# A change to a kernel

A Trainium2 kernel in Tile. Each change is traced through the code before it is run; then its result is given, and at the end why.

## The inputs

From the reference program:

~~~python
D_MODEL = 1024
BATCH = 1
SEQ = 1024
DEPTH = 1
DEC_BATCH = 8
DEC_SEQ = 8
PAST_LEN = 8192
PAGE_SIZE = 128
EPS = 1e-6
POOL_WINDOWS = (2, 4, 8, 16)
N_POOL_GROUPS = len(POOL_WINDOWS)
D_POOL = D_MODEL // 2
POOL_GROUP = D_POOL // N_POOL_GROUPS
POOL_BUF = max(POOL_WINDOWS) - 1
SSM_EXPAND = 2
D_INNER = SSM_EXPAND * D_MODEL
HEAD_DIM = 64
N_HEADS = D_INNER // HEAD_DIM
N_BC_GROUPS = 4
HEADS_PER_GROUP = N_HEADS // N_BC_GROUPS
D_STATE = 128
CONV_W = 4
D_XBC = D_INNER + 2 * N_BC_GROUPS * D_STATE
CHUNK = 128
N_BRANCH = 2
SPLITS = (D_POOL, 2 * D_POOL, 2 * D_POOL + D_INNER, 2 * D_POOL + D_INNER + D_XBC,
          2 * D_POOL + D_INNER + D_XBC + N_HEADS)
IN_COLS = 2 * D_POOL + D_INNER + D_XBC + N_HEADS + N_BRANCH * D_MODEL
kernel_name = "pool_ssd_gated_hybrid_step"
_drawn_inputs = setup_inputs
def setup_inputs(seed: int = 0) -> dict:
    key = jax.random.key(seed)
    ks = jax.random.split(key, 24)
    nrm = lambda k, shape, s: jax.random.normal(k, shape, jnp.float32) * s
    dt0 = jnp.exp(jax.random.uniform(ks[13], (DEPTH, N_HEADS), jnp.float32, np.log(1e-3), np.log(1e-1)))
    return {
        "x_prompt": nrm(ks[0], (BATCH, SEQ, D_MODEL), 1.0),
        "x_sample": nrm(ks[1], (DEC_BATCH, DEC_SEQ, D_MODEL), 1.0),
        "state_pool": nrm(ks[2], (DEPTH, DEC_BATCH, POOL_BUF, D_POOL), 1.0),
        "state_conv": nrm(ks[3], (DEPTH, DEC_BATCH, CONV_W - 1, D_XBC), 1.0),
        "state_ssm": nrm(ks[4], (DEPTH, DEC_BATCH, N_HEADS, HEAD_DIM, D_STATE), 0.5),
        "c_prompt": nrm(ks[5], (BATCH, D_MODEL), 1.0),
        "c_sample": nrm(ks[6], (DEC_BATCH, D_MODEL), 1.0),
        "w_ada": nrm(ks[7], (DEPTH, D_MODEL, 3 * D_MODEL), 0.5 * D_MODEL ** -0.5),
        "b_ada": nrm(ks[8], (DEPTH, 3 * D_MODEL), 0.02),
        "norm_g": 1.0 + nrm(ks[9], (DEPTH, D_MODEL), 0.05),
        "w_in": nrm(ks[10], (DEPTH, D_MODEL, IN_COLS), D_MODEL ** -0.5),
        "conv_w": nrm(ks[11], (DEPTH, CONV_W, D_XBC), CONV_W ** -0.5),
        "conv_b": nrm(ks[12], (DEPTH, D_XBC), 0.02),
        "dt_bias": dt0 + jnp.log(-jnp.expm1(-dt0)),
        "a_log": jnp.log(jax.random.uniform(ks[14], (DEPTH, N_HEADS), jnp.float32, 1.0, 16.0)),
        "d_skip": 1.0 + nrm(ks[15], (DEPTH, N_HEADS), 0.1),
        "ssm_norm_g": 1.0 + nrm(ks[16], (DEPTH, D_INNER), 0.05),
        "pool_w": nrm(ks[17], (DEPTH, N_POOL_GROUPS, POOL_GROUP, POOL_GROUP), POOL_GROUP ** -0.5),
        "pool_scale": 1.0 + nrm(ks[18], (DEPTH, D_POOL), 0.1),
        "w_pool_out": nrm(ks[19], (DEPTH, D_POOL, D_MODEL), D_POOL ** -0.5),
        "w_ssm_out": nrm(ks[20], (DEPTH, D_INNER, D_MODEL), D_INNER ** -0.5),
        "w_o": nrm(ks[21], (DEPTH, D_MODEL, D_MODEL), D_MODEL ** -0.5),
        "final_g": 1.0 + nrm(ks[22], (D_MODEL,), 0.05),
    }
def setup_inputs(seed=0):
    import zlib
    import numpy as np
    out = dict(_drawn_inputs(seed))
    spreads = {}
    factors = {'d_skip': 8.0, 'ssm_norm_g': 7.011, 'pool_scale': 5.987}
    for name, (base, spread) in spreads.items():
        noise = np.random.default_rng([zlib.crc32(name.encode()), seed]).standard_normal(out[name].shape)
        drawn = base * np.exp(spread * noise) if base else spread * noise
        out[name] = __import__('jax').numpy.asarray(drawn.astype(out[name].dtype))
    for name, factor in factors.items():
        out[name] = (out[name] * factor).astype(out[name].dtype)
    return out
~~~

## The kernel

This version passes the check below. Parts that the changes do not touch are left out, as marked.

~~~python
from contextlib import ExitStack
import concourse.bass as bass
import concourse.tile as tile
from concourse import mybir
from concourse.masks import make_identity
from concourse._compat import with_exitstack
F32 = mybir.dt.float32
F32R = mybir.dt.float32r
AF = mybir.ActivationFunctionType
ALU = mybir.AluOpType
PSUM = bass.MemoryType.PSUM
DRAM = bass.MemoryType.DRAM
# ... lines 13 to 15 left out
RAW = 3
TCKW = dict(schedule_with_timeline_sim=True)
P = 128
D = 1024
KT = D // P
SEQ = 1024
NB = 8
NS = 64
T = SEQ + NS
DI = 2048
NH = 32
# ... lines 27 to 37 left out
HF, SB = T // 2, T // 4
FAR = 1e30
@with_exitstack
def tile_pool_ssd_step(
    ctx: ExitStack, tc: tile.TileContext,
    x_prompt, x_sample, state_pool, state_conv, state_ssm, c_prompt, c_sample,
    w_ada, b_ada, norm_g, w_in, conv_w, conv_b, dt_bias, a_log, d_skip, ssm_norm_g,
    pool_w, pool_scale, w_pool_out, w_ssm_out, w_o, final_g,
    y_prompt, y_sample, new_pool_p, new_conv_p, new_ssm_p, new_pool_s, new_conv_s, new_ssm_s,
):
    nc = tc.nc
    uid = [0]
    def nm(s):
        uid[0] += 1
        return f"{s}_{uid[0]}"
# ... lines 53 to 59 left out
    def open_(name, bufs, side="left"):
        cm = tc.tile_pool(name=name, bufs=bufs, side=side, reuse_waits="tile")
        kept.append(cm)
# ... lines 63 to 67 left out
    hs = open_("hs", 3)
    pa = open_("pa", 1)
    right = tc.tile_pool(name="tf", bufs=1, side="right", reuse_waits="tile")
    tfp = right.__enter__()
    def G(shape=(P, T), dt=F32):
        return hp.tile(list(shape), dt, tag="G", name=nm("G"), bufs=8)
    def R(shape=(P, T), dt=F32):
        return hs.tile(list(shape), dt, tag="R", name=nm("R"), bufs=3)
    def Y4(pool, dt=F32R):
        return pool.tile([P, 4, T], dt, tag="Y", name=nm("Y"), bufs=2)
    def PB():
        return psB.tile([P, 512], F32, tag="ps", name=nm("ps"))
    def PA():
        return psA.tile([P, 512], F32, tag="mm", name=nm("mm"))
    def const(shape, name, dt=F32):
        return cp.tile(shape, dt, tag=name, name=name)
    load = nc.sync.dma_start
    store_ = nc.scalar.dma_start
    mm = nc.tensor.matmul
    act = nc.scalar.activation
    V = nc.vector
    ident = const([P, P], "ident")
    make_identity(nc, ident)
    blk = const([NS, NB], "blk")
    nc.gpsimd.memset(blk, 1.0)
    nc.gpsimd.affine_select(blk, blk, [[-8, NB]], ALU.is_ge, 0.0, base=0, channel_multiplier=1)
    nc.gpsimd.affine_select(blk, blk, [[8, NB]], ALU.is_ge, 0.0, base=7, channel_multiplier=-1)
    ones = const([P, P], "ones")
    nc.gpsimd.memset(ones, 1.0)
    eps = const([P, 1], "eps")
    nc.gpsimd.memset(eps, EPS)
    rc = const([P, 15], "rc")
    for t in range(15):
        nc.gpsimd.memset(rc[:, t:t + 1], 1.0 / (t + 1))
# ... lines 102 to 114 stand in the diff
    pscl = vT[:, 40:44]
    def c_turn():
        act(c9, c9, AF.Silu)
        ps = PB()
        for k in range(KT):
            nc.tensor.transpose(ps[:, k * 9:k * 9 + 9], c9[:, k * P:(k + 1) * P], ident[:9, :9])
        V.tensor_copy(scT[:, :, 0:9], ps[:, :72].rearrange("p (k b) -> p k b", b=9))
    def v_turn():
        ps = PB()
        nc.tensor.transpose(ps[:, :44], vb, ident[:44, :44])
        V.tensor_copy(vT, ps[:, :44])
        V.tensor_scalar(vT[:, 8:16], vT[:, 8:16], 1.0, None, ALU.add)
    def split(raw, kept=None, ncols=P, eng=None):
        hi = wp.tile([P, 4, P], F32R, tag="whi", name=nm("whi"), bufs=4)
        lo = wp.tile([P, 4, P], F32R, tag="wlo", name=nm("wlo"), bufs=4)
        ins = act(hi[:, :, :ncols], raw[:, :, :ncols], AF.Copy)
        if kept is not None:
            kept.append(ins.ins)
        (eng or nc.gpsimd).tensor_tensor(lo[:, :, :ncols], raw[:, :, :ncols], hi[:, :, :ncols].bitcast(F32), ALU.subtract)
        return hi, lo
    def raw_(shape=(P, 4, P)):
        return pa.tile(list(shape), F32, tag="raw", name=nm("raw"), bufs=RAW)
    def prep(src, nk):
        out = []
        with tc.high_priority(PRI):
            for k0 in range(0, nk, 4):
                raw = raw_()
                load(raw, src[k0 * P:(k0 + 4) * P, :].rearrange("(k p) c -> p k c", p=P))
                out.append(split(raw))
        return out
    def wcols(c0):
        return lambda: prep(w_in[0, :, c0:c0 + P], KT)
    xr = []
    xbig = [Y4(hs, F32), Y4(hs, F32)]
    ss = const([P, 9], "ss")
    rs = const([P, 9], "rs")
    hh_ = [None] * KT
    hl_ = [None] * KT
    def x_load(i):
        n = P if i < 8 else NS
        xt = R([P, D]) if i == 8 else xbig[i // 4][:, i % 4, :D]
        load(xt[:n], x_prompt[0, i * P:(i + 1) * P, :] if i < 8 else x_sample.rearrange("b t d -> (b t) d"))
        xr.append((xt, n))
    def x_square(i, eng):
        xt, n = xr[i]
        sqj = pa.tile([P, D], F32, tag="rawA", name=nm("sqj"), bufs=3)
        if eng is V:
            V.scalar_tensor_tensor(sqj[:n], xt[:n], 1.0, xt[:n], ALU.mult, ALU.mult, accum_out=ss[:n, i:i + 1])
        else:
            act(sqj[:n], xt[:n], AF.Square, accum_out=ss[:n, i:i + 1])
    def x_root(a, b):
        n = xr[a][1]
        act(rs[:n, a:b], ss[:n, a:b], AF.Sqrt, bias=eps[:n], scale=1.0 / D)
    def x_unit(a, b):
# ... lines 169 to 175 stand in the diff
            tf[k] = tfp.tile([P, T], F32, tag="tf", name=nm("tf"), bufs=8)
        px = PB()
        c = 0
        for i in range((0, *XG)[g3], XG[g3]):
            xt, n = xr[i]
            nc.tensor.transpose(px[:, c:c + n], xt[:n, k * P:(k + 1) * P], ident[:n, :n])
            c += n
        o = BLK[g3][0]
        if eng is not V and k % 2:
            act(tf[k][:, o:o + c], px[:, :c], AF.Copy)
        else:
            V.tensor_copy(tf[k][:, o:o + c], px[:, :c])
    pm, wraw = [None] * 2, {}
    wbig = [Y4(hp, F32), Y4(hp, F32)]
    md = const([P, 16, 9], "md")
    def ada_load(part, k):
        w = wbig[k // 4][:, k % 4, :D] if part == 0 else G((P, D))
        wraw[part, k] = w.rearrange("p (s c) -> p s c", s=2)
        load(wraw[part, k], w_ada[0, k * P:(k + 1) * P, 0:2 * D].rearrange("p (s h c) -> p s h c", s=2, h=2)[:, :, part])
    def ada_mm(part, k):
        if k == 0:
            pm[part] = PB()
        for j in range(4):
            mm(pm[part][32 * j:32 * j + 32, :256], scT[:, k, :], wraw[part, k][:, j // 2, j % 2 * 256:j % 2 * 256 + 256],
               start=(k == 0), stop=(k == KT - 1))
    def ada_end(part):
        mr = pa.tile([P, 256], F32, tag="rawA", name=nm("mr"), bufs=3)
        act(mr, pm[part][:, :256], AF.Copy)
        ps = PB()
        for i in range(2):
            nc.tensor.transpose(ps[:, i * P:(i + 1) * P], mr[:, i * P:(i + 1) * P], ident)
        pv = ps[:, :256].rearrange("p (i j b) -> p j i b", i=2, j=4)
        for s in (1, 0):
            m4 = slice(8 * s + 4 * part, 8 * s + 4 * part + 4)
# ... lines 210 to 219 left out
    def h_make(g3, ks):
# ... lines 221 to 224 left out
        for k in ks:
# ... lines 226 to 236 left out
            if e < w:
                ts_ = t[:, e:w].rearrange("p (b i) -> p b i", i=8)
                V.tensor_tensor(ts_, ts_, sc[:, 1:9].unsqueeze(2).to_broadcast([P, NB, 8]), ALU.mult)
                V.tensor_tensor(ts_, ts_, sh[:, 1:9].unsqueeze(2).to_broadcast([P, NB, 8]), ALU.add)
                act(hi, t, AF.Copy)
# ... lines 242 to 244 left out
    line = [0, {}]
# ... lines 246 to 253 left out
        line[0] = len(traced)
    def gemm(w, rh, rl, nk, done, blocks=GB):
        for _ in gemm_(w, rh, rl, nk, done, blocks):
            pass
    def gemm_(w, rh, rl, nk, done, blocks=GB):
        for o, n in blocks:
            ps = PA()
            for k in range(nk):
                hi, lo = w[k // 4]
                a, b = hi[:, k % 4, :], lo[:, k % 4, :]
                mm(ps[:, :n], a, rh[k][:, o:o + n], start=(k == 0), stop=False)
                mm(ps[:, :n], a, rl[k][:, o:o + n], start=False, stop=False)
                mm(ps[:, :n], b, rh[k][:, o:o + n], start=False, stop=(k == nk - 1))
            with tc.high_priority(PRI):
                done(o, n, ps)
            yield
    dtb = const([P, 2], "dtb")
    Dv = const([P, 16], "Dv")
    cvT = pa.tile([P, 120], F32, tag="cvT", name="cvT")
    def late_loads():
# ... lines 274 to 277 left out
        load(dtb[0:NH, 0:1], dt_bias[0].rearrange("(h o) -> h o", o=1))
# ... lines 279 to 283 left out
        ps = PB()
        nc.tensor.transpose(ps[:, :120], va, ident[:120, :120])
        nc.tensor.transpose(ps[:, 120:136], dx.rearrange("m h r -> m (h r)"), ident[:16, :16])
        V.tensor_copy(cvT, ps[:, :120])
        V.tensor_copy(Dv, ps[:, 120:136])
    def dram(name, shape, dt=F32):
        return dr.tile(list(shape), dt, tag=name, name=name)
    acs_d, E_d, dts_d = dram("acs_d", [9, NH, P]), dram("E_d", [NH, NS]), dram("dts_d", [P, T])
    yp_d = dram("yp", [P, 4, T])
    gs_d = [dram(f"gs{m}", [P, T]) for m in range(8)]
    gp_d = [dram(f"gp{m}", [P, T]) for m in range(8)]
    m1_d = [dram(f"m1{m}", [P, T]) for m in range(8)]
    z_d = [dram(f"z{g}", [P, 4, T]) for g in range(NG)]
    xbc_d = [dram(f"xbc{g}", [P, 6, T]) for g in range(NG)]
    ys_d = [dram(f"ys{g}", [P, 4, NS]) for g in range(NG)]
    wp_d = [dram(f"wp{m}", [P, 2, 4, P]) for m in range(8)]
    ws_d = [[dram(f"ws{g}{m}", [P, 2, 4, P]) for m in range(8)] for g in range(NG)]
    def behind(engine, n=0):
        of = (i for i in reversed(nc.cur_bb.bb.instructions) if i.engine == engine)
# ... lines 303 to 305 left out
    def splits():
# ... lines 307 to 312 left out
        def begin(n):
            raws[n] = gas[0].tile([P, 4, P], F32, tag="pw", name=nm("pw"), bufs=2)
            with tc.issue_after(paced()):
                store_(raws[n], jobs[n][0].rearrange("(k p) c -> p k c", p=P))
        def halve(n):
            raw, gain = raws[n], jobs[n][1]
            hi = gas[0].tile([P, 4, P], F32R, tag="ph", name=nm("ph"), bufs=1)
            with tc.issue_after(paced()):
                if gain is not None:
                    for k in range(4):
                        act(raw[:, k], raw[:, k], AF.Copy, scale=vT[:, gain + k:gain + k + 1])
                act(hi, raw, AF.Copy)
                store_(jobs[n][2][:, 0], hi.bitcast(F32))
            nc.gpsimd.tensor_tensor(raw.bitcast(F32R), raw, hi.bitcast(F32), ALU.subtract)
# ... lines 327 to 329 left out
        at = {}
        for n in range(len(jobs)):
            for f, step in ((end, 5), (begin, 0), (halve, 3)):
                at.setdefault(n * 17 // 5 + step, []).append((f, n))
# ... lines 334 to 340 left out
    def ready(d):
        def ws():
            with tc.high_priority(PRI):
                hi, lo = wtiles()
                load(hi.bitcast(F32), d[:, 0])
                load(lo.bitcast(F32), d[:, 1])
            return [(hi, lo)]
        return ws
    S2, S1, S3 = [None] * 4, [None] * 4, [None] * 4
    def a_part(i, j):
        sl = lambda s: slice(HF * i + SB * s, HF * i + SB * s + SB)
# ... lines 352 to 354 left out
    def s4_part(k, s):
        sl = slice(HF + SB * s, HF + SB * s + SB)
        return hh_[k][:, sl], hl_[k][:, sl]
    def combine():
        L_, R_ = slice(0, HF), slice(HF, T)
        big = []
        def parts(src, hi, lo):
            act(hi, src, AF.Copy)
            V.tensor_tensor(lo, src, hi.bitcast(F32), ALU.subtract)
        def room(lst, k):
            if lst is S1:
                lst[k] = (hs.tile([P, 2, HF], F32R, tag="sq", name="S1", bufs=1) if k == 3 else R((P, 2, HF), F32R))
            else:
                if k == 0:
                    big.append(Y4(hs).rearrange("p k (j n) -> p k j n", j=2))
# ... lines 370 to 375 left out
        for k in range(4):
# ... lines 377 to 381 left out
            act(S2[k][:, 0], a[:, L_], AF.Copy)
# ... lines 383 to 402 left out
    def pair_w(c0, c1, pri, early):
        def run():
            with tc.high_priority(pri):
                raws = []
                for j in range(2):
                    r = pa.tile([P, 4, 2, P], F32, tag="rawA", name=nm("rawA"), bufs=3)
# ... lines 409 to 411 left out
                    else:
                        for t, c in enumerate((c0, c1)):
                            load(r[:, :, t], rows_[:, c:c + P].rearrange("(k p) c -> p k c", p=P))
                    raws.append(r)
            b11, b12, b21, b22 = raws[0][:, :, 0], raws[0][:, :, 1], raws[1][:, :, 0], raws[1][:, :, 1]
            w = []
            def add(x):
                with tc.high_priority(pri):
                    w.append(split(x, highs, eng=V if early else None))
            def diff(dst, x, y, op=ALU.subtract, eng=V):
                with tc.high_priority(pri):
# ... lines 423 to 432 stand in the diff
                add(t2)
                yield
                add(t3)
                yield
                diff(b12, b12, b11)
                add(b12)
                yield
                add(b22)
                yield
            def steps():
                t3, t2 = raw_(), raw_()
                diff(t3, b22, b12)
                yield
                diff(t2, t3, b11, ALU.add)
                add(t2)
                add(t3)
                yield
                diff(b12, b12, b11)
                add(b12)
                add(b21)
                diff(t2, t2, b21, eng=nc.gpsimd)
                add(t2)
                add(b22)
# ... lines 456 to 458 left out
            add(b11)
            prep_q.append(steps())
            return w, prep_q[-1]
        return run
    prep_q = []
    turn = [0]
    def product(w, A, use):
        for s in range(2):
            turn[0] ^= 1
            p = (PA if turn[0] else PB)()[:, :SB]
            for k in range(4):
                hi, lo = w[0][:, k], w[1][:, k]
                ah, al = A(k, s)
                mm(p, hi, ah, start=(k == 0), stop=False)
                mm(p, hi, al, start=False, stop=False)
                mm(p, lo, ah, start=False, stop=(k == 3))
            with tc.high_priority(PRI):
                use(s, p)
    def strassen(w, d0, d1, early=False):
        def tmp(tag):
            return pa.tile([P, 2, SB], F32, tag=tag, name=nm(tag))
# ... lines 480 to 487 left out
        def fourth(s, p):
            out(d1, HF, u3, c2)(s, p)
            add(u2, u2)(s, p)
        s1, u2, u3, c2 = tmp("s1"), tmp("u2"), tmp("u3"), tmp("c2")
        if early:
            def fifth(s, p):
                out(d0, HF, s1, u3, ALU.subtract)(s, u3[:, s])
                out(d1, HF, s1, c2)(s, p)
                add(u2, u2)(s, p)
            product(w[0], a_part(0, 0), lambda s, p: act(s1[:, s], p, AF.Copy))
            yield
            product(w[1], a_part(0, 1), out(d0, 0, s1, c2))
            yield
            product(w[2], a_part(1, 1), lambda s, p: act(u3[:, s], p, AF.Copy))
# ... lines 502 to 510 left out
        product(w[0], a_part(0, 0), lambda s, p: act(s1[:, s], p, AF.Copy))
# ... lines 512 to 523 left out
    def pair(c0, c1, f0, f1, pri=PRI, early=False):
# ... lines 525 to 531 left out
        def run(w):
            w, prep = w
            prep_q.remove(prep)
            for _ in prep:
                pass
            its = [f0, f1]
            for n, _ in enumerate(strassen(w, *[next(it) for it in its])):
                between(n)
                yield
            between(6)
            yield
            for it in its:
                next(it, None)
            later.extend(its)
        get_w = pair_w(c0, c1, pri, early)
        def ws():
            w = get_w()
            for it in (f0, f1):
                next(it)
            return w
        return (ws, opening if early else run)
# ... lines 553 to 561 left out
                step()
            if n in (3, 4, 5) and prep_q:
                next(prep_q[0], None)
            while n == 6 and later:
                step()
    def to_dram(func, dst):
        yield
        def done(o, n, comb, buf):
            s = (o % HF) // SB
            comb(buf[:, s])
            act(buf[:, s], buf[:, s], func)
            if s:
                store_(dst[:, o + n - HF:o + n], buf.rearrange("p s n -> p (s n)"))
        yield done
    def dt_w():
        raw = pa.tile([P, KT, NH], F32, tag="rawA", name="dtw", bufs=3)
        load(raw, w_in[0, :, C_DT:C_DT + NH].rearrange("(k p) c -> p k c", p=P))
        return raw
    def dt_block(w, i):
        o, n = BLK[i]
        ps = PA()
        for kk in range(2):
            for part in (hh_, hl_):
                for r in range(4):
                    k = 4 * kk + r
                    mm(ps[32 * r:32 * r + 32, :n], w[:, k, :], part[k][:, o:o + n].bitcast(F32),
                       start=(kk == 0 and part is hh_), stop=(kk == 1 and part is hl_))
        s = pa.tile([P, HF], F32, tag=("s1", "u2", "u3")[i], name=nm("dts"))
        act(s[:, :n], ps[:, :n], AF.Identity, bias=dtb[:, 0:1])
        store_(dts_d[:, o:o + n], s[:, :n])
    gas = []
    CW_ = SEQ + 3 + 11 * NB
    def GA(shape):
        return gas[0].tile(list(shape), F32, tag="GA", name=nm("GA"), bufs=7)
# ... lines 596 to 598 left out
    def u_unit(gi):
# ... lines 600 to 605 left out
        up = GA([P, CW_])
        us = small([P, NB, 23], "us", 1)
        def done(o, n, comb, buf):
            e = min(o + n, SEQ) - o
            comb(up[:, 15 + o:15 + o + e], 0, e)
            if e < n:
                comb(us[:, :, 15:23], e, n, lambda t: t.rearrange("p (b t) -> p b t", t=8))
        yield done
        V.memset(up[:, 0:15], 0.0)
        ps = PB()
        nc.tensor.transpose(ps[:, :120], stp, ident[:120, :120])
        V.tensor_copy(us[:, :, 0:15], ps[:, :120].rearrange("p (b t) -> p b t", t=15))
        u64 = sm.tile([P, NB, 8], F32, tag="rsm", name=nm("u64"))
        act(u64, us[:, :, 15:23], AF.Copy)
        u15 = sm.tile([P, 27], F32, tag="t27", name=nm("u15"))
        act(u15[:, 0:15], up[:, SEQ:SEQ + 15], AF.Copy)
        yield
        a, av = up, us
        ab = [GA([P, T]) for _ in range(2)]
        for l in range(L):
# ... lines 626 to 628 left out
            bv = small([P, NB, 23], "bv", 2)
# ... lines 630 to 638 left out
        V.tensor_tensor(e[:, :wn - 1], a[:, 15:15 + wn - 1], rc[:, :wn - 1], ALU.mult)
# ... lines 640 to 644 left out
        ps = PB()
        nc.tensor.transpose(ps[:15, :P], u15[:, 0:15], ident)
        nc.tensor.transpose(ps[:NS, P:2 * P], u64.rearrange("p b t -> p (b t)"), ident)
        o15, o64 = [sm.tile([n, P], F32, tag="o27", name=nm("o15")) for n in (15, NS)]
        act(o15, ps[:15, :P], AF.Copy)
        act(o64, ps[:NS, P:2 * P], AF.Copy)
        store_(new_pool_p[0, 0, :, gi * P:(gi + 1) * P], o15)
        store_(new_pool_s[0, :, 7:15, gi * P:(gi + 1) * P], o64)
        y = up[:, :T]
        for o, n in BLK:
            ps = PB()
            mm(ps[:, :n], pwt, d[:, o:o + n], start=True, stop=True)
            act(y[:, o:o + n], ps[:, :n], AF.Copy, scale=pscl[:, gi:gi + 1])
        yp_[gi] = y
        yield 1
    def zp_unit(gi):
        yield
        sz = GA([P, T])
        def done(o, n, comb, buf):
            comb(sz[:, o:o + n])
            act(sz[:, o:o + n], sz[:, o:o + n], AF.Silu)
        yield done
        yield
# ... lines 668 to 673 stand in the diff
        in_line(every, True)
        raws = {}
        def w_load(t, j):
            raws[t, j] = raw_()
            c = C_G + D + t * P
            load(raws[t, j], w_in[0, j * 512:(j + 1) * 512, c:c + P].rearrange("(k p) c -> p k c", p=P))
        w = {}
        def w_split(t, j, eng=None):
            w[t, j] = split(raws[t, j], eng=eng)
        banks = {}
        def products(bi, ks):
            o, n = BLK[bi]
            for t in range(2):
                if (bi, t) not in banks:
                    banks[bi, t] = (PB if (bi, t) in ((1, 1), (2, 0), (2, 1)) else PA)()[:, :n]
            for k in ks:
                for t in range(2):
                    ps = banks[bi, t]
# ... lines 692 to 694 left out
                    mm(ps, a, rh, start=(k == 0), stop=False)
                    mm(ps, b, rh, start=False, stop=False)
                    mm(ps, a, rl, start=False, stop=(k == KT - 1))
        tags = iter(("s1", "u2", "u3", "c2", "s1", "u2"))
        def done(bi, t):
            o, n = BLK[bi]
            buf = pa.tile([P, HF], F32, tag=next(tags), name=nm("g0"))
            act(buf[:, :n], banks[bi, t], AF.Sigmoid)
            store_(gs_d[t][:, o:o + n], buf[:, :n])
        for i in range(9):
            x_load(i)
        for k in range(KT):
            if k == KT - 2:
                w_load(0, 0)
                w_load(1, 0)
            ada_load(0, k)
        for k in range(KT):
            if k == 2:
                w_load(0, 1)
                w_load(1, 1)
            ada_load(1, k)
        late = late_loads()
# ... lines 717 to 722 stand in the diff
        x_square(3, None)
        x_root(2, 4)
        for k in range(4):
            x_turn(0, k, V)
        x_unit(2, 4)
        x_square(4, None)
        x_root(4, 5)
        for k in range(4, 8):
# ... lines 731 to 741 stand in the diff
        for k in range(4, 8):
# ... lines 743 to 764 stand in the diff
        ada_mm(1, 1)
        w_split(0, 1, V)
        w_split(1, 1, V)
        products(1, range(4))
        h_make(2, range(4))
# ... lines 770 to 795 stand in the diff
                next(wst)
            if n < 5:
                next(sums)
        run(wz, hook)
        in_line(every)
    def conv_unit(mc, dst):
        stc = sm.tile([24, P], F32, tag="stc", name=nm("stc"), bufs=4)
        load(stc, state_conv[0, :, :, mc * P:(mc + 1) * P].rearrange("b t c -> (b t) c"))
        yield
        rp = GA([P, CW_])
        seg = rp[:, SEQ + 3:CW_].rearrange("p (b t) -> p b t", t=11)
        V.memset(rp[:, 0:3], 0.0)
        ps = PB()
        nc.tensor.transpose(ps[:, :24], stc, ident[:24, :24])
        act(seg[:, :, 0:3], ps[:, :24].rearrange("p (b t) -> p b t", t=3), AF.Copy)
        def done(o, n, comb, buf):
            e = min(o + n, SEQ) - o
            comb(rp[:, 3 + o:3 + o + e], 0, e)
            if e < n:
                comb(seg[:, :, 3:11], e, n, lambda t: t.rearrange("p (b t) -> p b t", t=8))
        yield done
        t27 = sm.tile([P, 27], F32, tag="t27", name=nm("t27"))
        act(t27[:, 0:24].rearrange("p (s t) -> p s t", t=3),
            rp[:, SEQ:SEQ + 88].rearrange("p (s t) -> p s t", t=11)[:, :, 0:3], AF.Copy)
        act(t27[:, 24:27], rp[:, SEQ + 88:SEQ + 91], AF.Copy)
        n = CW_ - 3
        d = GA([P, CW_])
# ... lines 823 to 827 left out
            if k < 3:
                yield 1
        s64 = sm.tile([P, NB, 8], F32, tag="rsm", name=nm("s64"))
        act(d[:, :SEQ], d[:, :SEQ], AF.Silu)
        act(s64, d[:, SEQ + 3:CW_].rearrange("p (b t) -> p b t", t=11)[:, :, 0:8], AF.Silu)
        store_(dst[:, :SEQ], d[:, :SEQ])
        store_(dst[:, SEQ:], s64.rearrange("p b t -> p (b t)"))
        ps = PB()
        nc.tensor.transpose(ps[:27, :P], t27, ident)
        o27 = sm.tile([27, P], F32, tag="o27", name=nm("o27"))
        act(o27, ps[:27, :P], AF.Copy)
# ... lines 839 to 874 stand in the diff
        nc.gpsimd.affine_select(mask, mask, [[1, P]], ALU.is_ge, 0.0, base=0, channel_multiplier=-1)
        nc.gpsimd.memset(maskS, 1.0)
        nc.gpsimd.affine_select(maskS, maskS, [[8, NB], [1, 8]], ALU.is_ge, 0.0, base=0, channel_multiplier=-1)
        nc.gpsimd.affine_select(maskS, maskS, [[-8, NB], [0, 8]], ALU.is_ge, 0.0, base=0, channel_multiplier=1)
        nc.gpsimd.tensor_copy(blkS.rearrange("p (b i) -> p b i", i=8), blk.unsqueeze(2).to_broadcast([NS, NB, 8]))
        for rr in range(3):
            nc.gpsimd.tensor_copy(blk3[32 * rr:32 * rr + 32], blk[:32, 0:4])
        F = 9 * NH
        s0 = sp.tile([P, 8 * P], F32, tag="dec", name="s0", bufs=2)
        s1 = sp.tile([P, NS], F32, tag="bt", name="s1", bufs=2)
        load(s0, dts_d[:, :SEQ])
        load(s1, dts_d[:, SEQ:])
        A = sp.tile([P, NH], F32, tag="A", name="A", bufs=1)
        load(A, a_log[0].partition_broadcast(P))
# ... lines 889 to 894 left out
        for c0 in (0, 4, 8):
            ps = PB()
# ... lines 897 to 899 left out
            for c in cs:
                n = P if c < 8 else NS
                nc.tensor.transpose(ps[:n, (c - c0) * P:(c - c0 + 1) * P], s0[:, c * P:c * P + n] if c < 8 else s1, ident)
            V.tensor_reduce(x[:, c0 * NH:(c0 + len(cs)) * NH].rearrange("p (c h) -> p c h", h=NH),
                            ps[:, :len(cs) * P].rearrange("p (c r h) -> p c h r", r=4, h=NH),
# ... lines 905 to 918 left out
        for kk in (15, 13, 11, 9, 7, 5, 3):
            V.scalar_tensor_tensor(p, p, 1.0 / kk, s2, ALU.add, ALU.mult)
            if kk in (11, 5):
# ... lines 922 to 926 left out
        V.tensor_tensor(a.rearrange("p (c h) -> p c h", h=NH), dtT,
                        A.unsqueeze(1).to_broadcast([P, 9, NH]), ALU.mult)
# ... lines 929 to 932 left out
        pa_ = PB()
        mm(pa_[:, :256], mask, a[:, :256], start=True, stop=True)
        mm(pa_[:NS, 256:F], maskS.rearrange("p b i -> p (b i)"), a[:NS, 256:F], start=True, stop=True)
        pt = PB()
        mm(pt[:, :256], ones, a[:, :256], start=True, stop=True)
        mm(pt[:NS, 256:F], blkS, a[:NS, 256:F], start=True, stop=True)
        ac = acT.rearrange("p c h -> p (c h)")
        wd = wdT.rearrange("p c h -> p (c h)")
        for n, f in ((P, slice(0, 256)), (NS, slice(256, F))):
# ... lines 942 to 946 left out
        for hf in range(2):
            nc.gpsimd.tensor_copy(sel3[:, hf], ident[:NS, 32 * hf:32 * hf + 32].unsqueeze(1).to_broadcast([NS, 3, 32]))
# ... lines 949 to 952 left out
        ps = PB()
        for hf in range(2):
            mm(ps[:96, hf * NH:(hf + 1) * NH], sel3[:, hf].rearrange("p r i -> p (r i)"), wdt, start=True, stop=True)
        V.tensor_copy(wd3.rearrange("p a h -> p (a h)"), ps[:96, :2 * NH])
        for c0 in range(0, 9, 4):
            cs = range(c0, min(c0 + 4, 9))
            n = sum(P if c < 8 else NS for c in cs)
            ps = PB()
            for c in cs:
                m = P if c < 8 else NS
                nc.tensor.transpose(ps[:NH, (c - c0) * P:(c - c0) * P + m], acT[:m, c, :], ident[:m, :m])
            at = sp.tile([P, 512], F32, tag="xd", name=nm("at"), bufs=2)[:NH]
            V.tensor_copy(at[:, :n], ps[:NH, :n])
            if c0 < NC:
                store_(acs_d[c0:c0 + 4].rearrange("c h t -> h c t"), at.rearrange("h (c t) -> h c t", t=P))
            else:
                store_(acs_d[NC, :, :NS], at[:, :NS])
                E = sp.tile([P, 512], F32, tag="h0", name=nm("E"), bufs=H0B)[:NH]
                act(E[:, :NS], at[:, :NS], AF.Exp, scale=-1.0)
                store_(E_d, E[:, :NS])
    SSTEPS = 18
    def decays(dec, g, c):
        S = P if c < NC else NS
        load(dec, acs_d[c, 8 * g:8 * g + 8, :S].partition_broadcast(S))
    def far(dec, c):
        if c < NC:
            nc.gpsimd.affine_select(dec, dec, [[0, 8], [1, P]], ALU.is_ge, FAR, base=0, channel_multiplier=-1)
        else:
            dS = dec.rearrange("p h (b i) -> p h b i", i=8)
            nc.gpsimd.affine_select(dS, dS, [[0, 8], [8, NB], [1, 8]], ALU.is_ge, FAR, base=0, channel_multiplier=-1)
            nc.gpsimd.affine_select(dS, dS, [[0, 8], [-8, NB], [0, 8]], ALU.is_ge, FAR, base=0, channel_multiplier=1)
# ... lines 984 to 987 left out
    def load_E(E2, g):
        for hh in range(2):
            load(E2[64 * hh:64 * hh + 64],
                 E_d[8 * g:8 * g + 8].rearrange("(q h) t -> h q t", h=2)[hh].partition_broadcast(64))
    def inner(xd, dec, S, state=None, cE=None):
        pi = PB()
        for q in range(4):
            o = [pi[64 * hh:64 * hh + 64, q * S:(q + 1) * S] for hh in range(2)]
            for hh in range(2):
                mm(o[hh], xd[:S, 2 * q + hh, :], dec[:S, 2 * q + hh], start=True, stop=state is None)
            for hh in range(2 if state is not None else 0):
                h = 2 * q + hh
                mm(o[hh], state[:, h * 64:h * 64 + 64], cE[:, h], start=False, stop=True)
        return pi[:, :4 * S].rearrange("p (q i) -> p q i", i=S)
    def spt(shape, tag, bufs, dt=F32):
        return sp.tile(list(shape), dt, tag=tag, name=nm(tag), bufs=bufs)
    def ssd_samples(g):
# ... lines 1005 to 1022 left out
        px = PB()
        for q in range(4):
            nc.tensor.transpose(px[:S, q * P:(q + 1) * P], xb[:, q], ident)
        pc = PB()
        mm(pc[:S, :S], Bf, Cf, start=True, stop=True)
# ... lines 1028 to 1035 left out
        for q in range(4):
            act(t[:, q], xb[:, q], AF.Copy, scale=Dv[:, 4 * g + q:4 * g + q + 1])
# ... lines 1038 to 1122 left out
    gpairs += [gpair(C_G + D + m * P, AF.Sigmoid, gs_d[m:m + 2]) for m in range(2, 8, 2)]
    light = zpairs + gpairs
    heavy = [upair(3)]
    for g in range(NG):
        heavy += [xpair(g, 0), xpair(g, 1), bcpair(g)]
        if g < 3:
            heavy.append(upair(2 - g))
    LAST = 10
    hst = [None] * NG
    CKL = ("sz", "xD", "v")
    def ckt(shape, tag, bufs=2):
        return (cl if tag in CKL else ca if tag in ("dec", "xb", "cE") else ck).tile(list(shape), F32, tag=tag, name=nm(tag), bufs=bufs)
    def finish(g, o, S, v, sz):
# ... lines 1136 to 1145 left out
        act(yhc, v, AF.Copy)
# ... lines 1147 to 1153 left out
    def chunk(g, c):
# ... lines 1155 to 1169 left out
        px = PB()
        for q in range(4):
            nc.tensor.transpose(px[:, q * P:(q + 1) * P], xb[:, q], ident)
        pbc = PB()
        nc.tensor.transpose(pbc[:, :P], Bf, ident)
        mm(pbc[:, P:2 * P], Bf, Cf, start=True, stop=True)
        bt = ckt([P, P], "bt", 2)
        act(bt, pbc[:, :P], AF.Copy)
        if c > 0:
            act(pbc[:, 2 * P:3 * P], Cf, AF.Copy)
        pxv = px.rearrange("p (h d) -> p h d", d=64)
        heads = slice(8 * g, 8 * g + 8)
# ... lines 1182 to 1189 left out
        for q in range(4):
            act(xD[:, q], xb[:, q], AF.Copy, scale=Dv[:, 4 * g + q:4 * g + q + 1])
        yield
        if c == 0:
            yh[g], yl[g] = [Y4(hs if g % 2 else hp) for _ in range(2)]
        pu = PB()
        mm(pu, bt, xw.rearrange("p h d -> p (h d)"), start=True, stop=True)
        pi = inner(xd, dec, P, *((hst[g], cE) if c > 0 else ()))
        hn = ckt([P, 512], "hst", 2)
        if c == 0:
            act(hn, pu, AF.Copy)
# ... lines 1201 to 1208 left out
        if c == NC - 1:
            pt = PB()
            for q in range(4):
                nc.tensor.transpose(pt[:, q * P:(q + 1) * P], hn[:, q * P:(q + 1) * P], ident)
            fo = ckt([P, 4, P], "xD")
            act(fo, pt.rearrange("p (q n) -> p q n", n=P), AF.Copy)
            store_(new_ssm_p[0, 0, 8 * g:8 * g + 8].rearrange("(q h) p n -> (h p) q n", h=2), fo)
    def p_split():
        ph, pl = Y4(hs), Y4(hs)
# ... lines 1218 to 1222 left out
        for gi in range(4):
            act(ph[:, gi], pl[:, gi].bitcast(F32), AF.Copy)
# ... lines 1225 to 1231 left out
    def run_units(units, ahead=1, beside=None):
        pend = {}
        widx = [i for i, u in enumerate(units) if u[0] is not None]
        nxt = 0
        done_w = 0
        for i, (pf, run) in enumerate(units):
            if pf is not None:
                while nxt < len(widx) and nxt <= done_w + ahead:
                    pend[widx[nxt]] = units[widx[nxt]][0]()
                    nxt += 1
                done_w += 1
                it = run(pend.pop(i))
# ... lines 1244 to 1246 left out
            else:
                run(None)
        while later:
            step()
    def plain(f):
        return (None, lambda w: f())
    def weave(main, side):
        out, j = [], 0
        for i, u in enumerate(main):
            out.append(u)
            e = (i + 1) * len(side) // len(main)
            out += side[j:e]
            j = e
        return out
    def to_conv():
        nonlocal right
        right.__exit__(None, None, None)
        right = tc.tile_pool(name="ga", bufs=1, side="right", reuse_waits="tile")
        gas.append(right.__enter__())
    def to_ssd():
# ... lines 1267 to 1270 left out
        right_all.append(sd_cm)
        def one(shape, name):
            return sd.tile(shape, F32, tag=name, name=name, bufs=1)
        mask, maskS, blkS = one([P, P], "mask"), one([NS, NB, 8], "maskS"), one([NS, NS], "blkS")
        dtT, acT, wdT = one([P, 9, NH], "dtT"), one([P, 9, NH], "acT"), one([P, 9, NH], "wdT")
        wd3, blk3, Elb = one([96, 2, NH], "wd3"), one([96, 4], "blk3"), one([P, NC, NH], "Elb")
        right = tc.tile_pool(name="sp", bufs=2, side="right", reuse_waits="tile")
        sp = right.__enter__()
        dt_steps.append(dt_end())
        next(dt_steps[0])
    dt_steps = []
    right_all = []
    sd = sp = mask = maskS = blkS = dtT = acT = wdT = wd3 = blk3 = Elb = None
    def pool_rows():
# ... lines 1285 to 1292 stand in the diff
    acc = [None] * 8
    yh, yl = [None] * NG, [None] * NG
    run_units(units, 1, lambda: next(pre, None))
    side = iter([it for g in range(NG) for it in [ssd_samples(g)] * SSTEPS])
    due, made_ = [0.0], [0]
    FIRST = 14
    def samples_beside():
        due[0] += 1
        if due[0] == 7 * LAST - 4:
            with behind(mybir.EngineType.SP):
                next(p_in)
        if due[0] == 7 * LAST - 3:
            with behind(mybir.EngineType.SP):
                first_g.append(R())
                load(first_g[0], gp_d[0])
                first_ws[0] = ready(wp_d[0])()
        if due[0] == 7 * LAST - 2:
# ... lines 1310 to 1314 left out
        if due[0] == 7 * LAST - 1:
            with behind(mybir.EngineType.Activation):
                next(seq[0])
        if due[0] == 7 * LAST:
# ... lines 1319 to 1324 left out
        while made_[0] < (due[0] - FIRST) * 4 * SSTEPS / (7 * LAST - FIRST - SPARE):
# ... lines 1326 to 1330 left out
    def to_chunks():
        nonlocal right, ca
        right.__exit__(None, None, None)
        right = tc.tile_pool(name="ca", bufs=3, side="right", reuse_waits="tile")
        ca = right.__enter__()
        right_all.append(right)
# ... lines 1337 to 1341 left out
    run_units(light[-LAST:], 1, samples_beside)
# ... lines 1343 to 1350 left out
    right = tc.tile_pool(name="ck", bufs=2, side="right", reuse_waits="tile")
    ck = right.__enter__()
    sq_acc = hs.tile([P, T], F32, tag="sq", name="sq_acc", bufs=1)
    def P_unit(m):
        def run(w):
            if m == 0:
                sg = first_g[0]
            else:
                sg = R()
                with behind(mybir.EngineType.SP):
                    load(sg, gp_d[m])
            def done(o, n, ps):
                V.tensor_tensor(sg[:, o:o + n], ps[:, :n], sg[:, o:o + n], ALU.mult)
            yield from gemm_(w, ph_, pl_, 4, done)
            store_(m1_d[m], sg)
        return (ready(wp_d[m]), run)
    def S_unit(g, m, done):
        def run(w):
            rh = [yh[g][:, q] for q in range(4)]
            rl = [yl[g][:, q] for q in range(4)]
            yield from gemm_(w, rh, rl, 4, done(m))
        return (ready(ws_d[g][m]), run)
    def s_done(m):
        if acc[m] is None:
            acc[m] = G()
            def done(o, n, ps, a=acc[m]):
                act(a[:, o:o + n], ps[:, :n], AF.Copy)
        else:
            def done(o, n, ps, a=acc[m]):
                V.tensor_tensor(a[:, o:o + n], ps[:, :n], a[:, o:o + n], ALU.add)
        return done
    prods = []
    for m in range(8):
        prods.append(P_unit(m))
# ... lines 1385 to 1388 left out
    def pieces():
        ws = first_ws
        nxt = len(ws)
        for i, (pf, run) in enumerate(prods):
            while nxt < len(prods) and nxt <= i + 1:
                ws[nxt] = prods[nxt][0]()
                nxt += 1
            yield from run(ws.pop(i))
    pc_ = pieces()
    wo_d = [dram(f"wo{k}", [P, 2, D]) for k in range(8)]
    def wo_splits():
        raws = {}
        for n in range(18):
# ... lines 1402 to 1407 left out
            if n < 16:
                hi = ck.tile([P, 512], F32R, tag="ph", name=nm("ph"), bufs=1)
                act(hi, raws[n], AF.Copy)
                store_(wo_d[n // 2][:, 0, n % 2 * 512:n % 2 * 512 + 512], hi.bitcast(F32))
# ... lines 1412 to 1460 left out
    ps = PB()
# ... lines 1462 to 1500 left out
    def m_done(m):
        r = R()
        load(r, gs_d[m])
        for j, ps in enumerate(rstd):
# ... lines 1505 to 1509 left out
        def done(o, n, ps):
            s = slice(o, o + n)
            V.tensor_tensor(a[:, s], ps[:, :n], a[:, s], ALU.add)
            if m < 7:
                s = slice(0, T)
                if o + n < T:
                    return
            V.tensor_tensor(a[:, s], a[:, s], r[:, s], ALU.mult)
            (nc.gpsimd if m < 7 else V).tensor_tensor(a[:, s], a[:, s], mt[:, s], ALU.add)
        return done
    def tail_unit(m):
        pf, run_ = S_unit(3, m, m_done)
        def run(w):
            for _ in run_(w):
                pass
            if m < 5:
                wo_prep(m, M)
            if m < 7:
                m_split(m, M8 if m < 4 else G)
            if m < 5:
                with tc.high_priority(PRIO):
                    samples[m]()
# ... lines 1532 to 1534 left out
    slots = [y[:, q] for y in y4 for q in range(4)]
    def late(shape, dt=F32R):
# ... lines 1537 to 1544 left out
        return wp.tile([P, 512], F32, tag=tag, name=nm("half"), bufs=4)
# ... lines 1546 to 1553 left out
    for half in range(2):
# ... lines 1555 to 1564 left out
        for half in range(2):
# ... lines 1566 to 1570 left out
        for half in range(2):
# ... lines 1572 to 1576 left out
        ps = PB()
# ... lines 1578 to 1581 left out
        for half in range(2):
# ... lines 1583 to 1593 left out
            q, s3 = hs.tile([P, T], F32, tag="sq", name="q", bufs=1)[:, :D], const([P, 4], "s3")
# ... lines 1595 to 1633 left out
def kernel(**inputs):
# ... lines 1635 to 1639 left out
    for name in _INS:
        a = _np.ascontiguousarray(inputs[name])
        arrays[f"in_{name}"] = a
        args.append(nc.dram_tensor(f"in_{name}", a.shape, mybir.dt.from_np(a.dtype), kind="ExternalInput").ap())
    for i, (shape, dtype) in enumerate(_OUTS):
        dt = mybir.dt.from_np(_np.dtype(dtype))
        args.append(nc.dram_tensor(f"out_{i}", shape, dt, kind="ExternalOutput").ap())
# ... lines 1647 to 1650 left out
~~~

## The check

Each version is built for the chip and then run in the instruction-level simulator with its race detector on. The run must end, and the outputs must be finite and agree with the reference within bounds. A version can fail by a data race, a semaphore race, a deadlock, NaN or inf, wrong values, a read of memory that it has not written, or a refusal by the build. The simulator fills memory that was never written with NaN and refuses most reads of bytes that still belong to an earlier tile. Tile gives a tile its slot at its first write; tiles of one tag take their slots in the order in which the code first writes them, while other ready work may be reordered; a deadlock over slots is found when the kernel is built. The race detector takes semaphore waits and drains, with what follows from them, as order. Queue order serves between TensorE's matmuls and transposes, except in the row-tile case below; on another engine it does not order a compute instruction's write after an earlier compute instruction's read, whatever the distance. It also counts as data races, when nothing orders them, two engines on one PSUM bank and 32-partition quadrant, reads included; two matmuls from different row tiles of one tiling mode into one bank and quadrant; and two Pool instructions in which different Q7 cores both read or both write the same 16 partitions, the cores being counted from each operand's start partition. A wait on an engine's compute instruction covers its earlier compute instructions. Most reads of SBUF or PSUM bytes last written under another tensor's name are refused, padding included.

## Change 1, to the kernel above

~~~diff
--- before.py
+++ after.py
@@ -102,13 +102,13 @@
     c9 = R([NB + 1, D])
     store_(c9[0:1, :], c_prompt)
     store_(c9[1:NB + 1, :], c_sample)
+    act(rc[:, 0:1], eps, AF.Silu)
+    nc.gpsimd.memset(rc[:, 0:1], 1.0)
     vb = sm.tile([44, P], F32, tag="stc", name="vb", bufs=4)
     store_(vb[0:16, :], b_ada[0, 0:2048].rearrange("(m p) -> m p", p=P))
     store_(vb[16:24, :], norm_g[0].rearrange("(m p) -> m p", p=P))
     store_(vb[24:40, :], ssm_norm_g[0].rearrange("(m p) -> m p", p=P))
     store_(vb[40:44, :], pool_scale[0].rearrange("(m p) -> m p", p=P))
-    act(rc[:, 0:1], eps, AF.Sqrt)
-    nc.gpsimd.memset(rc[:, 0:1], 1.0)
     scT = const([P, KT, 32], "scT")
     nc.gpsimd.memset(scT, 0.0)
     vT = const([P, 44], "vT")
@@ -169,7 +169,7 @@
         n = xr[a][1]
         V.reciprocal(rs[:n, a:b], rs[:n, a:b])
         for i in range(a, b):
-            V.tensor_scalar(xr[i][0][:n], xr[i][0][:n], rs[:n, i:i + 1], None, ALU.mult)
+            (nc.gpsimd if i in (5, 6) else V).tensor_scalar(xr[i][0][:n], xr[i][0][:n], rs[:n, i:i + 1], None, ALU.mult)
     tf = [None] * KT
     def x_turn(g3, k, eng=None):
         if g3 == 0:
@@ -423,10 +423,11 @@
                     eng.tensor_tensor(dst, x, y, op)
             def first_steps():
                 t3, t2 = raw_(), raw_()
+                diff(t3, b22, b12)
+                diff(t2, t3, b11, ALU.add)
+                yield
                 add(b11)
                 add(b21)
-                diff(t3, b22, b12)
-                diff(t2, t3, b11, ALU.add)
                 diff(b21, t2, b21)
                 yield
                 add(b21)
@@ -668,6 +669,26 @@
         V.tensor_tensor(sz, yp_[gi], sz, ALU.mult)
         store_(yp_d[:, gi], sz)
         yield 1
+    gate_d = dram("gate_d", [NB + 1, D])
+    gw, gp2 = {}, []
+    def gate_load(k):
+        gw[k] = hs.tile([P, D], F32, tag="sq", name=nm("gk"), bufs=1) if k % 4 == 3 else R((P, D))
+        load(gw[k], w_ada[0, k * P:(k + 1) * P, 2 * D:])
+    def gate_mm(k):
+        if k == 0:
+            gp2.append(PB())
+        for j in range(4):
+            mm(gp2[0][32 * j:32 * j + 32, :256], scT[:, k, :], gw[k][:, 256 * j:256 * j + 256], start=(k == 0), stop=(k == KT - 1))
+    def gate_bias():
+        bg = tfp.tile([P, 256], F32, tag="bg", name="bg", bufs=1)
+        nc.gpsimd.memset(bg, 0.0)
+        for j in range(4):
+            load(bg[32 * j:32 * j + NB + 1], b_ada[0, 2 * D + 256 * j:2 * D + 256 * j + 256].partition_broadcast(NB + 1))
+        return bg
+    def gate_end(bg):
+        V.tensor_tensor(bg, gp2[0][:, :256], bg, ALU.add)
+        for j in range(4):
+            load(gate_d[:, 256 * j:256 * j + 256], bg[32 * j:32 * j + NB + 1])
     def first():
         ET = mybir.EngineType
         every = (ET.PE, ET.Activation, ET.DVE, ET.Pool, ET.SP)
@@ -717,6 +738,7 @@
         next(late)
         x_square(0, V)
         x_square(1, V)
+        c_turn()
         x_root(0, 2)
         x_unit(0, 2)
         x_square(2, None)
@@ -731,11 +753,11 @@
             x_turn(0, k)
         x_unit(4, 5)
         x_square(5, None)
-        x_square(7, V)
         x_square(6, None)
-        x_root(5, 8)
         for k in range(4):
             x_turn(1, k)
+        x_square(7, V)
+        x_root(5, 8)
         x_unit(5, 8)
         x_square(8, None)
         x_root(8, 9)
@@ -743,22 +765,24 @@
             x_turn(1, k)
         x_unit(8, 9)
         v_turn()
-        for k in range(2):
+        ada_mm(0, 0)
+        for k in range(4):
             x_turn(2, k)
-        c_turn()
-        for k in range(2, 4):
-            x_turn(2, k)
-        for k in range(4):
-            ada_mm(0, k)
+            if k % 2:
+                ada_mm(0, 1 + k // 2)
         w_split(0, 0)
         w_split(1, 0)
-        for k in range(4, 8):
-            ada_mm(0, k)
+        ada_mm(0, 3)
         x_turn(2, 4)
+        ada_mm(0, 4)
+        x_turn(2, 5)
+        ada_mm(0, 5)
+        ada_mm(0, 6)
+        ada_mm(0, 7)
+        x_turn(2, 6)
         ada_end(0)
         h_make(0, range(4))
-        for k in range(5, 8):
-            x_turn(2, k)
+        x_turn(2, 7)
         products(0, range(4))
         h_make(1, range(4))
         ada_mm(1, 0)
@@ -770,26 +794,34 @@
         for k in range(2, 8):
             ada_mm(1, k)
         products(2, range(2))
+        dtw = dt_w()
+        run, (wz, wst) = light[0][1], light[0][0]()
+        bg = gate_bias()
+        for k in range(4):
+            gate_load(k)
+        next(wst)
         ada_end(1)
-        dtw = dt_w()
         products(2, range(2, 4))
         for bi in range(3):
             h_make(bi, range(4, 8))
         for bi in range(3):
             products(bi, range(4, 8))
-        run, (wz, wst) = light[0][1], light[0][0]()
+            for k in range(2 * bi, min(2 * bi + 2, 4)):
+                gate_mm(k)
+                gate_load(k + 4)
         next(wst)
-        for bi in range(2):
+        for bi in range(3):
             for t in range(2):
                 done(bi, t)
         sums = combine()
-        next(sums)
-        for t in range(2):
-            done(2, t)
-        next(late, None)
         for i in range(3):
             dt_block(dtw, i)
             next(sums)
+        for k in range(4, 8):
+            gate_mm(k)
+        next(late, None)
+        next(sums)
+        gate_end(bg)
         next(wst)
         def hook(n):
             if 0 < n < 4:
@@ -839,36 +871,6 @@
         store_(new_conv_p[0, 0, :, mc * P:(mc + 1) * P], o27[0:3])
         store_(new_conv_s[0, :, :, mc * P:(mc + 1) * P], o27[3:27])
         yield 1
-    gate_d = dram("gate_d", [NB + 1, D])
-    sel9 = const([P, NB + 1], "sel9")
-    nc.gpsimd.tensor_tensor(sel9, ident[:, 0:9], ident[:, 32:41], ALU.add)
-    nc.gpsimd.tensor_tensor(sel9, sel9, ident[:, 64:73], ALU.add)
-    nc.gpsimd.tensor_tensor(sel9, sel9, ident[:, 96:105], ALU.add)
-    def gate_unit(half):
-        c = slice(2 * D + half * 512, 2 * D + half * 512 + 512)
-        def ws():
-            out = []
-            for j in range(4):
-                w = GA([P, 2, 512])
-                load(w, w_ada[0, 2 * j * P:(2 * j + 2) * P, c].rearrange("(k p) c -> p k c", p=P))
-                out.append(w)
-            return out
-        def run(w):
-            bg = GA([P, 512])[:NB + 1]
-            load(bg, b_ada[0, c].partition_broadcast(NB + 1))
-            pg = PB()
-            for kk in range(2):
-                for r in range(4):
-                    k = 4 * kk + r
-                    mm(pg[32 * r:32 * r + 32, :], scT[:, k, :], w[k // 2][:, k % 2], start=(kk == 0), stop=(kk == 1))
-            gs = pa.tile([P, 512], F32, tag="c2", name=nm("gs"))
-            act(gs, pg, AF.Copy)
-            yield
-            ps = PB()
-            mm(ps[:NB + 1, :], sel9, gs, start=True, stop=True)
-            V.tensor_tensor(bg, ps[:NB + 1, :], bg, ALU.add)
-            store_(gate_d[:, half * 512:half * 512 + 512], bg)
-        return (ws, run)
     H0B = 4
     def dt_end():
         nc.gpsimd.memset(mask, 1.0)
@@ -1285,8 +1287,8 @@
         with behind(mybir.EngineType.SP):
             load(new_pool_s[0, :, 0:7, :], state_pool[0, :, 8:15, :])
     first()
-    units = [plain(to_conv), light[1], gate_unit(0), light[2], gate_unit(1), plain(pool_rows)]
-    units += weave(heavy, light[3:-LAST])
+    units = [plain(to_conv), light[1], plain(pool_rows)]
+    units += weave(heavy, light[2:-LAST])
     pre = splits()
     units.append(plain(lambda: [None for _ in pre]))
     units.append(plain(to_ssd))
~~~

### Trace

1. Inventory, in the diff's order.
 - The table-warming `act(rc[:, 0:1], eps, ...)` and its memset move above the `vb` loads, and Sqrt becomes Silu.
 - `x_unit`: rows i = 5 and 6 scale on Pool.
 - `first_steps`: the two `diff` calls that make t3 and t2 go first, with a new yield before `add(b11)`.
 - New gate code: `gate_d`, tiles `gw` (tag R, bufs 3; tag sq, bufs 1), one PB bank `gp2`, `bg` [P,256] in `tfp`. The Pool memset, SP loads, PE matmuls, a VectorE add and SP stores are its instructions.
 - `first()`: `c_turn` earlier; x_square(7)/x_root(5,8) later; `ada_mm(0,k)` interleaved with `x_turn(2,k)`; `dt_w()` and `light[0][0]()` now before `ada_end(1)`; gate steps around the products; `sums` and `late` reordered.
 - `sel9` and `gate_unit` removed; `units` loses the gate units and the index becomes `light[2:-LAST]`.

2. Table warming. `rc[:, 0:1]` was set to 1.0 in the `rc` loop, is overwritten with Silu(eps) by ACT, then set to 1.0 again by Pool. The final value is 1/(0+1) = 1.0, and both overwrites are tracked writes to one tile. The values close.

3. Pool scaling. `xr[i][0][:n]` and `rs[:n, i:i + 1]` are SBUF operands, with n = 128 for i = 5 and 6. The Trainium skill (PSUM page) bars Pool only from PSUM. Each Q7 core reads and writes its own 16 partitions of one row tile, and the later transposes depend on the tile. Legal.

4. `c_turn` early. It reads c9, loaded at the top, and writes `scT[:, :, 0:9]` over the zero memset. The first reader is `ada_mm(0, 0)`, later in the code. Columns 9 to 31 stay zero, written by the memset.

5. Gate matmuls. For j = 0..3 the output is partitions 32j..32j+31, columns 0..255 of one bank. Each quadrant has its own start at k = 0 and seven accumulating trips. The stationary operand has 128 rows, so these are different column tiles of one row tile, the same form as `ada_mm`. 256 fp32 is 1 KiB, inside the bank. `gate_end` adds all 128 partitions against `bg`, which the Pool memset filled completely. It stores rows 32j..32j+8 into 256 columns each, covering 4 x 256 = 1024 columns of `gate_d`. Sound.

6. R and sq slots. c9 is released after `c_turn`, x8 after `x_turn(2, 7)`. Gate rows 0,1,2 take R and row 3 takes sq; rows 4,5,6 and 7 follow once `gate_mm(0..3)` have read theirs. Could `combine`'s S1 tiles, also R and sq, stall on rows 4..7? These rows are released by `gate_mm(4..7)`, behind only three `dt_block` calls on PE. Those need PA banks, and `(0,0)`, `(0,1)`, `(1,0)` show that PA has at least three; all are emptied by the preceding `done` calls. So no cycle is seen here, though combine's middle is left out.

7. Tag rawA in pool `pa`, bufs = 3. Its users in this stretch are `sqj`, `mr` (in `ada_end`), `dtw` (in `dt_w`) and the two `r` tiles of `pair_w`. All carry `tag="rawA"` and `bufs=3`.
 - Before: the order was mr of `ada_end(1)`, dtw, r0, r1. mr is dead after its transposes, leaving three live tiles.
 - After: `dtw = dt_w()`, then `light[0][0]()` which runs `pair_w`'s loop `for j in range(2)` and loads r0 and r1, and only later `ada_end(1)`, whose first line allocates mr and writes it with `act(mr, pm[part][:, :256], AF.Copy)`.
 The earlier sqj tiles and mr of `ada_end(0)` have finished, so dtw, r0 and r1 take the three slots. mr(1) is a fourth tile. First writes within a tag follow code order, so mr(1) cannot slip ahead. Does one of the three free itself without mr(1)?

8. dtw. Its readers are `dt_block(dtw, i)`, which loop kk = 0,1 and r = 0..3, so k = 0..7, and read `hh_[k]` and `hl_[k]` for all eight. `hh_[4..7]` come from `h_make(bi, range(4, 8))`, placed after `ada_end(1)`. Part 1 of `ada_end` writes `md` slots 4..7 and 12..15 (`m4 = slice(8 * s + 4 * part, ...)`), the scale and shift of those k. The lines that turn them into `sc` and `sh` are left out, but part 0 supplies only slots 0..3 and 8..11. So dtw is released only after mr(1) is written.

9. r0 and r1. r0 holds b11 and b12, r1 holds b21 and b22. The first `next(wst)`, before `ada_end(1)`, now does only the t3 and t2 diffs, which read b22, b12 and b11. The final users are `add(b12)` and `add(b22)` at the end of `first_steps`, reached after several more yields, through later `next(wst)` calls and the hook.
 Could these splits run early on a reordering schedule? Each `split` takes a whi and a wlo slot, bufs = 4. The gate weights `w[0,0]`, `w[1,0]`, `w[0,1]`, `w[1,1]` fill all four. The pair `w[t,0]` frees after `products(2, range(2, 4))`; the pair `w[t,1]` frees after `products(2, range(4, 8))`, which needs `hh_[4..7]`. At most two of the pair's seven splits fit before that. `add(b12)` and `add(b22)` are the last two, so they need `hh_[4..7]` as well, hence mr(1).

10. The cycle is therefore closed: mr(1) waits for a rawA slot; dtw waits for `h_make` of k = 4..7; r0 and r1 wait for splits behind products of those same k; and `h_make` of k = 4..7 waits for mr(1). The release is per tile, so partial use of r0 does not help. The left-out lines 409 to 411 choose only how r is loaded, since the tile call and an else branch are printed.

11. Remaining places. `next(late, None)` now follows the `dt_block` calls. `dtb`'s load stands above the transposes of the second half, but where the yield stands is left out. With the gate units gone, `light[2:-LAST]` takes `light[2]` into the weave, so no light unit is lost or doubled. `bg` takes 1 KiB in `tfp` and is last read before `to_conv` closes it.

12. Weighing. The gate arithmetic and the other hunks close. The slot cycle on rawA does not depend on timing: four tiles must be live in three slots, and each of the older three needs the fourth. It would be met while the kernel is built, before any simulation. The forecast is a deadlock.

Verdict before the run: it deadlocks (chance of passing: 6 in 100).

### Result

The version deadlocked.

~~~text
DeadlockException: Deadlock detected!
Tile R_101_773 (needed by I-774, InstDMACopy from kernel.py::676) is waiting for a slot of tag 'R' of pool 'hs' (bufs=3); all of that tag's slots are held by R_84_660, R_85_662, R_86_664.
Tile mr_90_672 (needed by I-673, InstActivation from kernel.py::203) is waiting for a slot of tag 'rawA' of pool 'pa' (bufs=3); all of that tag's slots are held by dtw_648, rawA_82_650, rawA_83_652.
If the tiles on a line above must be live at the same time, raise bufs= for their tag or give some of them another tag.
  line 1649, in kernel: with tile.TileContext(nc, **TCKW) as tc:
~~~

## Trying a fix

Steps 7 to 10: `mr_90_672` is mr(1); `dtw_648`, `rawA_82_650` and `rawA_83_652` hold rawA's three slots. `R_101_773`, a `gate_load`, waits behind gate rows 0 to 2, a consequence. mr needs a slot outside rawA; "c2", idle here, keeps the early loads.

~~~diff
--- before.py
+++ after.py
@@ -200,5 +200,5 @@
                start=(k == 0), stop=(k == KT - 1))
     def ada_end(part):
-        mr = pa.tile([P, 256], F32, tag="rawA", name=nm("mr"), bufs=3)
+        mr = pa.tile([P, 256], F32, tag="c2", name=nm("mr"))
         act(mr, pm[part][:, :256], AF.Copy)
         ps = PB()
~~~

Both mr tiles are dead after their transposes, before `done(1, 1)` first writes its "c2" tile, so the single slot turns over in code order. 256 columns fit under the 544 that the tag already has, so `pa` does not grow. The three rawA tiles may then live together. Left risks: S1 tiles queued behind gate rows 4 to 7, the later `next(late, None)` against `dtb`, and room for `bg`. A pass is more likely than not. Chance of passing: 72 in 100.

The patched version passed the check.

The pass confirms the cycle through rawA and that the R wait was no separate fault; the patched version was not run on a chip. The patch cures the fault for the check and keeps the change's order. "mr needs a slot outside rawA" is too strong: `dtw` could leave instead, or `ada_end(1)` could go before `light[0][0]()`. `done(1, 1)` now follows mr in the "c2" slot, but by step 8 the products that it reads already depend on mr(1).

## Why change 1 failed

The rule that decides the case comes from the check's statement: a tag's slots are given at the first write, and tiles of one tag are first written in code order. A waiting tile can therefore not overtake its holders. Before the change, `mr` of `ada_end(1)` stood ahead of `dtw` and both `r` tiles, so none of them had to be released for it.

On a chip. The build stops while the instructions are being ordered, so no program exists and nothing reaches a chip.

The trace in hindsight. Steps 7 to 10 hold, and the run bears them out. Step 8 rested on left-out lines for how `md` becomes `sc` and `sh`; the result fits that reading. Step 6 saw no cycle in R, and the message lists an R wait; the patched version keeps the gate rows in R and sq and passes, so that wait was no separate fault. Its pass also bears out steps 3 and 5 and settles the doubt of step 11 about the yield in `late_loads`, as to the check.

To carry over. When a change adds tiles to a tag or reorders their first writes, list per tag the tiles in order of first write against `bufs=`. For each tile beyond that count, check whether the last use of some holder can finish without the tile that waits; if none can, the build deadlocks.
